# A change to a kernel

A Trainium2 kernel in Tile. Each change is traced through the code before it is run; then its result is given, and at the end why.

## The inputs

From the reference program:

~~~python
D_MODEL = 1024
BATCH = 1
SEQ = 512
DEPTH = 2
CHUNK = 64
HEAD_DIM = 64
ATT_HEADS = 6
ATT_WIDTH = ATT_HEADS * HEAD_DIM
ATT_LEFT_CHUNKS = 8
ATT_BAND = (ATT_LEFT_CHUNKS + 1) * CHUNK
REL_CLIP = 128
CONV_WIDTH = D_MODEL // 4
CONV_KERNEL = 31
RET_HEADS = 6
RET_WIDTH = RET_HEADS * HEAD_DIM
D_MIX = ATT_WIDTH + CONV_WIDTH + RET_WIDTH
D_IN = 3 * ATT_WIDTH + 2 * CONV_WIDTH + 4 * RET_WIDTH
SPLITS = (ATT_WIDTH, 2 * ATT_WIDTH, 3 * ATT_WIDTH,
          3 * ATT_WIDTH + 2 * CONV_WIDTH,
          3 * ATT_WIDTH + 2 * CONV_WIDTH + RET_WIDTH,
          3 * ATT_WIDTH + 2 * CONV_WIDTH + 2 * RET_WIDTH,
          3 * ATT_WIDTH + 2 * CONV_WIDTH + 3 * RET_WIDTH)
D_FF = 4 * D_MODEL
ROPE_BASE = 10000.0
EPS = 1e-6
NEG_INF = -1e30
MLA_HEADS = 6
MLA_NOPE = 64
MLA_ROPE = 32
MLA_V = 64
MLA_Q_LORA = 256
MLA_KV_LORA = 128
NSA_HEADS = 6
NSA_KV_HEADS = 2
NSA_GROUP = NSA_HEADS // NSA_KV_HEADS
NSA_BRANCHES = 3
CMP_LEN = 32
CMP_STRIDE = 16
CMP_HIDDEN = 128
def setup_inputs(seed=0):
    out = dict(first_inputs(seed))
    for name, value in second_inputs(seed + 1).items():
        if name != "x":
            out[name + "_2"] = value
    return out
def setup_inputs(seed=0):
    import zlib
    import numpy as np
    out = dict(_drawn_inputs(seed))
    spreads = {}
    factors = {'norm_mlp_pre': 2.995,
     'norm_mlp_post': 3.146,
     'conv_ln_g': 3.345,
     'conv_ln_b': 3.552,
     'ffn1_norm_2': 8.0,
     'mix_norm_2': 8.0,
     'mla_q_norm_2': 8.0,
     'mla_kv_norm_2': 8.0,
     'nsa_gate_bias_2': 8.0,
     'nsa_cmp_pos_k_2': 8.0,
     'nsa_cmp_w1_k_2': 3.269,
     'nsa_cmp_w2_k_2': 3.128,
     'nsa_cmp_pos_v_2': 14.96,
     'ffn2_norm_2': 8.0,
     'final_norm_2': 8.167}
    for name, (base, spread) in spreads.items():
        noise = np.random.default_rng([zlib.crc32(name.encode()), seed]).standard_normal(out[name].shape)
        drawn = base * np.exp(spread * noise) if base else spread * noise
        out[name] = __import__('jax').numpy.asarray(drawn.astype(out[name].dtype))
    for name, factor in factors.items():
        out[name] = (out[name] * factor).astype(out[name].dtype)
    return out
~~~

## The kernel

This version passes the check below. Parts that the changes do not touch are left out, as marked.

~~~python
from contextlib import ExitStack
import numpy as np
import concourse.bacc as bacc
import concourse.bass as bass
import concourse.tile as tile
from concourse import mybir
from concourse.bass_utils import run_bass_kernel_spmd
from concourse.masks import make_identity
F32 = mybir.dt.float32
F32R = mybir.dt.float32r
I32 = mybir.dt.int32
AF = mybir.ActivationFunctionType
ALU = mybir.AluOpType
AX = mybir.AxisListType
PSUM = bass.MemoryType.PSUM
T = 512
D = 1024
KD = D // 128
NEG = -1e30
EPS = 1e-6
HALVES = ((0, 256), (256, 512))
FULL = ((0, 512),)
# ... lines 23 to 30 left out
RAW_BUFS = 3
W_BUFS = 4
AHEAD = 2
SLOTS = 50
MIX1 = dict(b=6, v=8, c=2)
MIX2 = dict(b=6, v=4, w=4, c=2, x=1)
FFN = dict(a=26)
BANKS = dict(d=2, s=2, t=2, o=2)
LAGS = dict(rq=(1,), rk=(1,), nq=(1,), kc=(1,), ks=(1,), kw=(1,))
# ... lines 40 to 44 left out
CONV_STEP = 2
# ... lines 46 to 63 left out
    cq, ckv, kr, nq, kc, vc, ks, vs, kw, vw, gate, sq, sk, sv = off[:14]
# ... lines 65 to 86 left out
    def __init__(self):
        self.chunks, self.pos, self.seq = [], {}, []
    def add(self, blocks):
        cur = None
        for key, width, src in blocks:
            if cur is None or cur[0] + width > 1024:
                cur = [0, []]
                self.chunks.append(cur)
            self.pos[key] = (len(self.chunks) - 1, cur[0], width)
            cur[1].append((cur[0], src))
            cur[0] += width
    def lin(self, name, l, kname, cols):
        self.add(((kname, l, k), len(cols), (name, l, np.arange(128 * k, 128 * k + 128), cols)) for k in range(KD))
class Blank:
    def __getattr__(self, name):
        return self
    def __call__(self, *args, **kwargs):
        return self
    __getitem__ = __enter__ = __call__
    def __exit__(self, *args):
        return False
# ... lines 108 to 110 left out
    def weave(a, b, lead):
        out = list(a[:lead])
        for i in range(max(len(a) - lead, len(b))):
            out += list(b[i:i + 1]) + list(a[lead + i:lead + i + 1])
        return out
# ... lines 116 to 134 left out
    def down(key, name, l, part):
        p.add((key + (l, f, o), 128, (name, l, rr(f), rr(o))) for o in range(8) for f in range(*part))
# ... lines 137 to 175 left out
def _pack_weights(chunks, inputs):
    w = np.zeros((len(chunks), 128, 1024), np.float32)
    for i, (n, parts) in enumerate(chunks):
        for off, (name, l, rows, cols) in parts:
            m = inputs[name][l]
            ok = cols >= 0
            if ok.all() and (np.diff(cols) == 1).all() and (np.diff(rows) == 1).all():
                b = m[rows[0]:rows[-1] + 1, cols[0]:cols[-1] + 1]
                w[i, :, off:off + len(cols)] = b
# ... lines 185 to 189 left out
VEC = {}
def _vec_cols():
    n = 0
    def put(key, cols):
        nonlocal n
        VEC[key] = (n, cols)
        n += cols
# ... lines 197 to 211 left out
NVEC = _vec_cols()
def _pack_vec(inp):
    v = np.zeros((128, NVEC), np.float32)
    def put(key, a):
        o, n = VEC[key]
        v[:, o:o + n] = a
# ... lines 218 to 234 left out
def _bias_master(rel_bias):
    p = np.arange(128)[:, None]
    c = np.arange(512)[None, :]
    idx = np.clip(p + 384 - c, -128, 128) + 128
    m = rel_bias[:, :, idx]
    m[:, :, np.broadcast_to((c >= 448) & (p < 64), idx.shape)] = NEG
    return np.ascontiguousarray(m.astype(np.float32, copy=False))
def _tables():
# ... lines 243 to 245 left out
    half = 32
# ... lines 247 to 259 left out
        ret[h // 2, 2, r] = c64 * gk
        ret[h // 2, 3, r] = s64 * gk
    tabs["ret"] = ret
    def rope(rot):
        h = rot // 2
        fr = (f(500000.0) ** (-np.arange(h, dtype=f) / f(h))).astype(f)
        a = (pos[None, :] * fr[:, None]).astype(f).astype(np.float64)
        return np.concatenate([np.cos(a)] * 2, 0), np.concatenate([-np.sin(a), np.sin(a)], 0)
    c, s = rope(16)
    nc_, ns = np.ones((128, T)), np.zeros((128, T))
    for g in range(2):
        nc_[64 * g:64 * g + 16] = c
        ns[64 * g:64 * g + 16] = s
    c, s = rope(32)
    tabs["rope"] = np.stack([nc_, ns, np.concatenate([c, s, c, s], 0)])
    q = np.arange(128)[:, None]
    k = np.arange(512)[None, :]
    tabs["causal"] = np.where(k - 384 > q, -NEG, 0.0)
    qq = np.arange(T).reshape(4, 128).T[:, :, None, None]
    b = np.arange(32)[None, None, None, :]
    ok = (16 * b + 31 <= qq) & (b < 31)
    tabs["cmpm"] = np.broadcast_to(np.where(ok, 0.0, -NEG), (128, 4, 6, 32)).reshape(128, 768)
    tabs["cmpv"] = (np.arange(T).reshape(4, 128).T >= 31).astype(f)
    return {k: np.ascontiguousarray(v, dtype=f) for k, v in tabs.items()}
CONSTS = ("ident", "one1", "m256", "m64", "tri", "neg1", "identr", "smask", "vec", "cmpv")
class Normed:
    def __init__(self, prog):
        self.hi, self.lo = ([prog.R(n) for _ in range(KD)] for n in ("hh", "hl"))
        self.rb, self.rt = prog.S(s="rb"), prog.SM("rt")
class Prog:
    def __init__(self, nc, tc, es, A, out, plan):
        self.nc, self.tc, self.A, self.out, self.plan = nc, tc, A, out, plan
        P = lambda n, b, **k: es.enter_context(tc.tile_pool(name=n, bufs=b, **k))
        self.cst = P("cst", 1)
        self.small = P("small", 24)
        self.rawp = P("raw", RAW_BUFS)
        self.wp = P("wts", W_BUFS)
        self.slots = P("s", SLOTS)
        self.dram = P("dram", 8, space=bass.MemoryType.DRAM)
        self.pools = {}
        self.ps = {t: P("ps_" + t, b, space=PSUM) for t, b in BANKS.items()}
        self.n = 0
        self.turn = 0
        self.eng = ENG0
        self.cur, self.loaded, self.live = -1, 0, {}
        self.record = not plan.seq
        if not self.record:
            self.consts()
        else:
            self.__dict__.update(dict.fromkeys(CONSTS, nc))
            self.ones = dict.fromkeys((1024, 256, 128), nc)
    def phase(self, name, **bufs):
        es = ExitStack()
        self.pools = {t: es.enter_context(self.tc.tile_pool(name=self.nm(name + t), bufs=b)) for t, b in bufs.items()}
        return es
    def nm(self, s):
        self.n += 1
        return f"{s}_{self.n}"
    def S(self, dt=F32, s="t"):
        return self.slots.tile([128, 512], dt, tag="s", name=self.nm(s))
    def R(self, s="r"):
        return self.S(F32R, s)
    def AR(self, s="a"):
        return self.pools["a"].tile([128, 512], F32R, tag="a", name=self.nm(s))
    def big(self, dt=F32, s="big"):
        return self.pools["b"].tile([128, 1280], dt, tag="b", name=self.nm(s))
    def V(self, s="v"):
        return self.pools["v"].tile([128, 384], F32, tag="v", name=self.nm(s))
    def W(self, s="w"):
        return self.pools["w"].tile([128, 256], F32, tag="w", name=self.nm(s))
    def SM(self, s="sm"):
        return self.small.tile([128, 32], F32, tag="sm", name=self.nm(s))
    def bank(self, t, w):
        return self.ps[t].tile([128, w], F32, tag=t, name=self.nm("p" + t))
    def pd(self, w=512):
        return self.bank("d", w)
    def psc(self, w=512):
        return self.bank("s", w)
    def ptr(self, w=512):
        return self.bank("t", w)
    def po(self, w=512):
        return self.bank("o", w)
    def pf(self, w=512):
        turns = "".join(t * b for t, b in BANKS.items())
        self.turn = (self.turn + 1) % len(turns)
        return self.bank(turns[self.turn], w)
    def consts(self):
        nc, A = self.nc, self.A
        def c(nm, shape, dt=F32):
            return self.cst.tile(shape, dt, tag=nm, name=nm)
        self.ident = c("ident", [128, 128])
        make_identity(nc, self.ident)
        self.ones = {}
        for d in (1024, 256, 128):
            self.ones[d] = c(f"ones{d}", [128, 1])
            nc.vector.memset(self.ones[d], 1.0 / d)
        self.one1 = c("one1", [128, 1])
        nc.vector.memset(self.one1, 1.0)
        self.m256 = c("m256", [128, 128])
        nc.vector.memset(self.m256, 1.0 / 256)
        self.m64 = c("m64", [128, 128])
        nc.vector.memset(self.m64, 0.0)
        nc.vector.memset(self.m64[0:64, 0:64], 1.0 / 64)
        nc.vector.memset(self.m64[64:128, 64:128], 1.0 / 64)
        self.tri = c("tri", [128, 128], F32R)
        nc.gpsimd.memset(self.tri.bitcast(F32), -1.0)
        nc.gpsimd.affine_select(self.tri, self.tri, pattern=[[-1, 128]], compare_op=ALU.is_ge,
                                fill=0.0, base=0, channel_multiplier=1)
        self.neg1 = c("neg1", [128, 128], F32R)
        nc.gpsimd.memset(self.neg1.bitcast(F32), -1.0)
        self.identr = c("identr", [128, 128], F32R)
        nc.vector.tensor_copy(self.identr, self.ident)
        self.smask = c("smask", [128, 128], F32R)
        nc.gpsimd.memset(self.smask.bitcast(F32), NEG)
        nc.gpsimd.affine_select(self.smask, self.smask, pattern=[[-1, 128]], compare_op=ALU.is_ge,
                                fill=0.0, base=0, channel_multiplier=1)
        self.vec = c("vec", [128, NVEC])
        nc.sync.dma_start(self.vec, A["vec"])
        self.cmpv = c("cmpv", [128, 4])
        nc.sync.dma_start(self.cmpv, A["cmpv"])
    def v(self, key, l, j=0, n=1):
        o, _ = VEC[key, l]
        return self.vec[:, o + j:o + j + n]
    def chunk(self, c):
        nc, seq = self.nc, self.plan.seq
        recent = seq[max(0, self.cur + 1 - W_BUFS):self.cur + 1]
        if c not in recent:
            self.cur += 1
            if self.record:
                seq.append(c)
            assert seq[self.cur] == c
        while self.loaded < min(self.cur + 1 + AHEAD, len(seq)):
            i = seq[self.loaded]
            self.loaded += 1
            n = self.plan.chunks[i][0]
            raw = self.rawp.tile([128, 1024], F32, tag="raw", name=self.nm("raw"))
            nc.sync.dma_start(raw[:, :n], self.A["w"][i][:, :n])
            h = self.wp.tile([128, 1024], F32R, tag="wh", name=self.nm("wh"))
            lo = self.wp.tile([128, 1024], F32R, tag="wl", name=self.nm("wl"))
            nc.scalar.activation(h[:, :n], raw[:, :n], AF.Copy)
            eng = nc.gpsimd if self.eng["wlo"] == "g" else nc.vector
            eng.tensor_tensor(lo[:, :n], raw[:, :n], h[:, :n].bitcast(F32), op=ALU.subtract)
            self.live[i] = (h, lo, raw)
        return self.live[c]
    def blk(self, key):
        c, o, w = self.plan.pos[key]
        h, lo, _ = self.chunk(c)
        return h[:, o:o + w], lo[:, o:o + w]
    def blk_raw(self, key):
        c, o, w = self.plan.pos[key]
        return self.chunk(c)[2][:, o:o + w]
    def dense(self, ps, keys, rh, rl, t0=0, t1=512, first=True, last=True):
        mm, n = self.nc.tensor.matmul, len(keys)
        for j, key in enumerate(keys):
            h, lo = self.blk(key)
            mm(ps, h, rh[j][:, t0:t1], start=first and j == 0, stop=False)
            mm(ps, h, rl[j][:, t0:t1], start=False, stop=False)
            mm(ps, lo, rh[j][:, t0:t1], start=False, stop=last and j == n - 1)
    def lin(self, name, l, hd, bank=None):
        ps = (bank or self.pd)()
        self.dense(ps, [(name, l, k) for k in range(KD)], hd.hi, hd.lo)
        return ps
    def lin_tok(self, name, l, hd, width, tt, banks, sink):
        mm = self.nc.tensor.matmul
        ps = {t: b(width) for t, b in zip(tt, banks)}
        for k in range(KD):
            wh, wl = self.blk((name, l, k))
            for t in tt:
                s = slice(128 * t, 128 * t + 128)
                mm(ps[t], hd.hi[k][:, s], wh, start=k == 0, stop=False)
                mm(ps[t], hd.lo[k][:, s], wh, start=False, stop=False)
                mm(ps[t], hd.hi[k][:, s], wl, start=False, stop=k == KD - 1)
        for t in tt:
            sink(t, ps[t], hd.rt[:, t:t + 1])
    def scaled(self, ps, hd, s="sc"):
        t = self.S(s=s)
        self.nc.vector.tensor_tensor(t, ps, hd.rb, op=ALU.mult)
        return t
    def open_mix(self, tok, names, l, hd, sink, halves):
        name, width = tok
        ps = [self.pd() for _ in names]
        for t0, t1 in HALVES if halves else FULL:
            self.lin_tok(name, l, hd, width, range(t0 // 128, t1 // 128), (self.psc, self.ptr) * 2, sink)
            for p, nm in zip(ps, names):
                self.dense(p[:, t0:t1], [(nm, l, k) for k in range(KD)], hd.hi, hd.lo, t0, t1)
        return ps
    def copy(self, kind, dst, src, scale=None):
        nc, e = self.nc, self.eng[kind]
        if e == "a":
            nc.scalar.activation(dst, src, AF.Identity, scale=1.0 if scale is None else scale)
        elif scale is None:
            (nc.vector if e == "v" else nc.gpsimd).tensor_copy(dst, src)
        else:
            (nc.vector if e == "v" else nc.gpsimd).tensor_scalar(dst, src, scale, None, op0=ALU.mult)
    def hi(self, dst, src, scale=1.0):
        self.nc.scalar.activation(dst, src, AF.Copy, scale=scale)
    def lo(self, dst, src, hi, scale=None):
        if scale is None:
            self.nc.vector.tensor_tensor(dst, src, hi.bitcast(F32), op=ALU.subtract)
        else:
            self.nc.vector.scalar_tensor_tensor(dst, src, scale, hi.bitcast(F32), op0=ALU.mult, op1=ALU.subtract)
    def split(self, src, scale=None, s="sp"):
        h, l = self.R(s + "h"), self.R(s + "l")
        self.hi(h, src, 1.0 if scale is None else scale)
        self.lo(l, src, h, scale)
        return h, l
    def movings(self, src, scale=None):
        lo, out = self.R("ml"), []
        for half in range(2):
            a, b = slice(64 * half, 64 * half + 64), slice(64 - 64 * half, 128 - 64 * half)
            m = self.R("mh")
            self.hi(m[a], src[a], 1.0 if scale is None else scale)
            self.copy("mh", m[b], src[a], scale)
            self.lo(lo[a], src[a], m[a], scale)
            out.append((m, lo, a))
        return out
    def qk(self, ps, st, mv, c, stop=True):
        m, lo, a = mv
        self.nc.tensor.matmul(ps, st, m[:, c], start=True, stop=False)
        self.nc.tensor.matmul(ps, st[a], lo[a, c], start=False, stop=stop)
    def still(self, src, half, scale=None):
        a, b = slice(64 * half, 64 * half + 64), slice(64 - 64 * half, 128 - 64 * half)
        s = self.R("st")
        self.hi(s[a], src[a], 1.0 if scale is None else scale)
        self.lo(s[b], src[a], s[a], scale)
        return s
    def rstd(self, pc, n):
        nc = self.nc
        v, y, a = (self.SM(x)[:, :n] for x in "vya")
        yi = y.bitcast(I32)
        nc.vector.tensor_scalar(v, pc, EPS, None, op0=ALU.add)
        nc.vector.tensor_scalar(yi, v.bitcast(I32), 1, None, op0=ALU.logical_shift_right)
        nc.vector.tensor_scalar(yi, yi, -1, 0x5F3759DF, op0=ALU.mult, op1=ALU.add)
        for _ in range(3):
            nc.vector.tensor_tensor(a, y, y, op=ALU.mult)
            nc.vector.scalar_tensor_tensor(a, a, -0.5, v, op0=ALU.mult, op1=ALU.mult)
            nc.vector.scalar_tensor_tensor(y, a, 1.5, y, op0=ALU.add, op1=ALU.mult)
        return y
    def bcast_rows(self, y, nt, g, bank=None):
        nc = self.nc
        bt = self.S(s="bt")
        nc.vector.tensor_copy(
            bt[:, :nt * 128].rearrange("p (n r) -> p n r", n=nt * g),
            y.rearrange("p (n o) -> p n o", o=1).to_broadcast([128, nt * g, 128 // g]))
        rb = (bank or self.ptr)(nt * 128)
        for t in range(nt):
            s = slice(128 * t, 128 * t + 128)
            nc.tensor.transpose(rb[:, s], bt[:, s], self.ident)
        return rb
    def mean_rstd(self, accs, d, t0=0, t1=512, bank=None):
        nc, nt = self.nc, (t1 - t0) // 128
        pc = (bank or self.ptr)(nt)
        for t in range(nt):
            for i, acc in enumerate(accs):
                nc.tensor.matmul(pc[:, t:t + 1], acc[:, t0 + 128 * t:t0 + 128 * t + 128], self.ones[d],
                                 start=i == 0, stop=i == len(accs) - 1)
        return self.rstd(pc, nt)
    def rms_bcast(self, accs, d, t0=0, t1=512, bank=None):
        return self.bcast_rows(self.mean_rstd(accs, d, t0, t1, bank), (t1 - t0) // 128, 1, bank)
    def add_sq(self, acc, x, first):
        nc = self.nc
        if first:
            nc.scalar.activation(acc, x, AF.Square)
            return
        t = self.S(s="sq")
        w = t[:, :acc.shape[-1]]
        nc.scalar.activation(w, x, AF.Square)
        nc.gpsimd.tensor_tensor(acc, acc, w, op=ALU.add)
    def gained(self, x, g, hd, k, t0=0, t1=512):
        s, g = slice(t0, t1), g[:, k:k + 1]
        self.nc.scalar.activation(hd.hi[k][:, s], x[:, s], AF.Identity, scale=g)
        self.nc.vector.scalar_tensor_tensor(hd.lo[k][:, s], x[:, s], g, hd.hi[k][:, s].bitcast(F32),
                                            op0=ALU.mult, op1=ALU.subtract)
    def factor(self, hd, accs, t0=0, t1=512):
        nc, a, b = self.nc, t0 // 128, t1 // 128
        y = self.mean_rstd(accs, 1024, t0, t1, self.po)
        nc.vector.tensor_copy(hd.rt[:, a:b], y)
        nc.scalar.activation(hd.rb[:, t0:t1], self.bcast_rows(y, b - a, 1, self.po), AF.Copy)
    def softmax(self, scores, master, gate=None, negated=True):
        nc = self.nc
        st = self.SM("st")
        P = self.big(s="P")
        P = [P[:, o:o + 128 * (qt + 1)] for qt, o in enumerate((0, 128, 384, 768))]
        for qt in range(4):
# ... lines 544 to 565 left out
        for qt in range(4):
            self.copy(f"nm{qt}", P[qt], P[qt], r[:, qt:qt + 1])
        return self.transpose_p(P)
    KOFF = (0, 512, 896, 1152)
    def key_parts(self, t):
        return [t[:, o:o + 512 - 128 * kt] for kt, o in enumerate(self.KOFF)]
    def transpose_p(self, P):
        nc = self.nc
        out = self.big(s="pt")
        for kts in ((0,), (1,), (2, 3)):
            pt, o = self.ptr(), 0
            for kt in kts:
                for qt in range(kt, 4):
                    nc.tensor.transpose(pt[:, o:o + 128], P[qt][:, 128 * kt:128 * kt + 128], self.ident)
                    o += 128
            a = self.KOFF[kts[0]]
            self.copy(f"pt{kts[0]}", out[:, a:a + o], pt[:, :o])
        return self.key_parts(out)
    def pipeline(self, jobs):
        going = []
        def advance():
            for entry in list(going):
                kind, job, stage, wait = entry
                if wait:
                    entry[3] -= 1
                elif next(job, self) is self:
                    going.remove(entry)
                else:
                    entry[2:] = stage + 1, (LAGS.get(kind, ()) + (0,) * 32)[stage + 1]
# ... lines 595 to 598 left out
        while going:
            advance()
    def pv(self, po, v, o, pts, start=True, stop=True):
        for kt in range(4):
            for i, pt in enumerate(pts):
                a = 64 * i
                self.nc.tensor.matmul(po[a:a + 64, 128 * kt:512], v[kt][:, o + a:o + a + 64], pt[kt],
                                      start=start and kt == 0, stop=stop and kt == 3, skip_group_check=True)
    def mix1(self, l, hd, halves):
        nc, A = self.nc, self.A
        mm = nc.tensor.matmul
        mix = {}
        rv, av = {}, {}
        def v_sink(dst):
            def sink(t, ps, r):
                dst[t] = self.V("v")
                self.copy("av", dst[t], ps, r)
            return sink
# ... lines 617 to 668 left out
        def gate_ret(p):
            ps = self.lin(("w_in", "rg", p), l, hd)
            g, th = self.scaled(ps, hd), self.S(s="th")
            nc.scalar.activation(th, g, AF.Tanh, scale=0.5)
            nc.vector.scalar_tensor_tensor(th, th, 1.0, g, op0=ALU.add, op1=ALU.mult)
            yield
            y = ys.pop(p)
            nc.vector.scalar_tensor_tensor(y, y, 0.5, th, op0=ALU.mult, op1=ALU.mult)
            mix[5 + p] = self.split(y, s="mr")
        th, cy = {}, {}
        def conv_gate(p):
            ps = self.lin(("w_in", "cg", p), l, hd)
            th[p] = self.scaled(ps, hd)
            nc.scalar.activation(th[p], th[p], AF.Tanh, scale=0.5)
            nc.vector.scalar_tensor_tensor(th[p], th[p], 1.0, hd.rb, op0=ALU.add, op1=ALU.mult)
            yield
        def conv_in(p):
            ps = self.lin(("w_in", "ca", p), l, hd)
            y = cy[p] = self.pools["c"].tile([128, 544], F32, tag="cy", name=self.nm("cy"))
            nc.gpsimd.memset(y[:, 0:30], 0.0)
            nc.vector.scalar_tensor_tensor(y[:, 30:542], ps, 0.5, th.pop(p), op0=ALU.mult, op1=ALU.mult)
            yield
# ... lines 691 to 726 left out
        def values():
            self.lin_tok(("w_in", "av"), l, hd, 384, range(4), (self.pd, self.pd, self.psc, self.ptr), v_sink(av))
            yield
        aq, ak = {}, {}
        def att_q(p):
            ps = self.lin(("w_in", "aq", p), l, hd)
            ps = self.scaled(ps, hd)
            aq[p] = [self.still(ps, i, 0.125) for i in range(2)]
            yield
        def att_k(p):
            ps = self.lin(("w_in", "ak", p), l, hd)
            ak[p] = self.movings(self.scaled(ps, hd))
            yield
        def attention(p, half):
            q, k = aq[p][half], ak[p][half]
            master = self.S(s="mst")
            nc.sync.dma_start(master, A["bias"][l, 2 * p + half])
            def scores(qt, ps):
                self.qk(ps, q[:, 128 * qt:128 * qt + 128], k, slice(0, 128 * (qt + 1)))
            pts[p, half] = yield from self.softmax(scores, master, negated=False)
# ... lines 747 to 753 left out
        def out(o):
            ps = self.pd()
            self.dense(ps, [("wo1", l, k, o) for k in WOUT1_A], [mix[k][0] for k in WOUT1_A],
                       [mix[k][1] for k in WOUT1_A])
            f.append(self.S(s="f"))
            nc.scalar.activation(f[o], ps, AF.Copy)
            yield
# ... lines 761 to 767 left out
        before = iter(())
# ... lines 769 to 783 left out
        def sink(o, ps, t0, t1):
            s = slice(t0, t1)
            nc.vector.tensor_tensor(f[o][:, s], ps, f[o][:, s], op=ALU.add)
            if o < 7:
                self.add_sq(acc[:, s], f[o][:, s], o == 0)
            else:
                nc.scalar.activation(last[:, s], f[o][:, s], AF.Square)
# ... lines 791 to 804 left out
    def residual2(self, xs, scale, g_next, final=False):
# ... lines 806 to 808 left out
        def sink(o, ps, t0, t1):
            s = slice(t0, t1)
            nc.vector.scalar_tensor_tensor(xs[o][:, s], ps, scale, xs[o][:, s], op0=ALU.mult, op1=ALU.add)
            if not final:
                self.gained(xs[o], g_next, hd, o, t0, t1)
            self.add_sq(acc[:, s], xs[o][:, s], o == 0)
# ... lines 815 to 827 left out
        return sink, done, hd
    def ffn(self, parts, head, names, l, hd, evict, partial):
        act = {}
        n = len(parts)
# ... lines 832 to 845 left out
        def down(i, last=False):
            fs = range(*parts[i])
            args = (lambda o: [(("d", names[0]), l, f, o) for f in fs]), [act[f][0] for f in fs], [act[f][1] for f in fs]
            if last:
                return args
            for o in range(8):
                ps = self.pf()
                self.dense(ps, args[0](o), *args[1:])
                partial(i, o, ps)
            for f in fs:
                del act[f]
# ... lines 857 to 871 left out
            def evict(ps):
                r = self.S(s="relu")
                nc.vector.scalar_tensor_tensor(r, ps, 0.0, hd.rb, op0=ALU.max, op1=ALU.mult)
                nc.scalar.activation(r, r, AF.Square)
                h, lo = self.act("ah"), self.act("al")
                self.hi(h, r)
                self.lo(lo, r, h)
                return h, lo
            def partial(i, o, ps):
                if i == 0:
                    f[o] = self.S(s="f")
                    nc.scalar.activation(f[o], ps, AF.Copy)
                else:
                    nc.vector.tensor_tensor(f[o], ps, f[o], op=ALU.add)
# ... lines 886 to 889 left out
    def ffn2(self, i, l, xs, hd, g_after, head, final=False):
        nc = self.nc
        def evict(pg, pu):
            g, u, th, h, lo = self.scaled(pg, hd), self.S(s="u"), self.S(s="th"), self.act("ah"), self.act("al")
            nc.vector.scalar_tensor_tensor(u, pu, 0.5, hd.rb, op0=ALU.mult, op1=ALU.mult)
            nc.scalar.activation(th, g, AF.Tanh, scale=0.5)
            nc.vector.scalar_tensor_tensor(g, th, 1.0, g, op0=ALU.add, op1=ALU.mult)
            nc.vector.tensor_tensor(g, g, u, op=ALU.mult)
            self.hi(h, g)
            self.lo(lo, g, h)
            return h, lo
        def partial(_, o, ps):
            nc.vector.scalar_tensor_tensor(xs[o], ps, 0.5, xs[o], op0=ALU.mult, op1=ALU.add)
# ... lines 903 to 908 left out
    def mix2(self, l, hd, xs, kept):
# ... lines 910 to 914 left out
        def stick_in(nm, p):
            opened[p][nm[2]] = self.lin(("w_in_2", nm, p), l, hd)
            self.stick_side(opened[p], nm[2], hd)
            yield
        def values():
            nx["v"] = {}
            self.lin_tok(("w_in_2", "nv"), l, hd, 256, range(4), (self.pd, self.pd, self.po, self.po),
                         self.values_to(nx["v"]))
            yield
        def out(o):
            if o == 0:
                for j in range(8):
                    xs[j] = self.S(s="x")
                    nc.sync.dma_start(xs[j], kept[j])
            ps = self.pd()
            self.dense(ps, [("wo2", l, k, o) for k in WOUT2_A], [mix[k][0] for k in WOUT2_A],
                       [mix[k][1] for k in WOUT2_A])
            nc.vector.tensor_tensor(xs[o], ps, xs[o], op=ALU.add)
            yield
        kinds = dict(
# ... lines 935 to 937 left out
            misc=lambda: self.misc(l, hd, cx), mla=lambda h: self.mla_head(l, cx, mix, h),
            nq=lambda p: self.nsa_in(l, hd, nx, "nq", p), kc=lambda: self.nsa_in(l, hd, nx, "kc"),
            vc=lambda: self.nsa_in(l, hd, nx, "vc"), ks=lambda: self.nsa_in(l, hd, nx, "ks"),
            kw=lambda: self.nsa_in(l, hd, nx, "kw"), nv=values, cw1=lambda nm: self.compress(l, nx, nm),
# ... lines 942 to 945 left out
    def values_to(self, dst):
        def sink(t, ps, r):
            dst[t] = self.W("v")
            self.copy("sv", dst[t], ps, r)
        return sink
    def stick_side(self, opened, nm, hd):
        ps = self.scaled(opened[nm], hd)
        opened[nm] = [self.still(ps, half) for half in range(2)] if nm == "k" else self.movings(ps, 0.125)
    def stick(self, hd, mix, sv, p, opened):
        nc = self.nc
        mm = nc.tensor.matmul
# ... lines 957 to 960 left out
        po = self.po()
        sp = [[self.key_parts(self.big(F32R, "sp")) for _ in "hl"] for _ in range(2)]
        def first(kt):
            n, zs = 512 - 128 * kt, []
            for half in range(2):
                ps = (self.psc, self.ptr)[half]()
                z = ps[:, :n]
                self.qk(z, ks[half][:, 128 * kt:128 * kt + 128], qs[half], slice(128 * kt, 512))
                e = self.S(s="e")[:, :n]
                i = nc.scalar.activation(e, z, AF.Abs)
                if p == 0 and kt == 3 and half == 0:
                    with self.tc.issue_after(i.ins):
                        i = nc.scalar.preload_act_table_set("natural_log_exp_and_others")
                    with self.tc.issue_after(i.ins):
                        nc.scalar.activation(e, e, AF.Exp, scale=-1.0)
                else:
                    nc.scalar.activation(e, e, AF.Exp, scale=-1.0)
                nc.scalar.activation(e, e, AF.Ln, bias=self.one1)
                nc.vector.scalar_tensor_tensor(e, z, 0.0, e, op0=ALU.max, op1=ALU.add)
                nc.gpsimd.affine_select(e[:, 0:128], e[:, 0:128], pattern=[[1, 128]], compare_op=ALU.is_gt,
                                        fill=0.0, base=0, channel_multiplier=-1)
                h, lo = sp[half][0][kt], sp[half][1][kt]
                self.copy("sph", h, e)
                self.lo(lo, e, h)
                zs.append(ps)
            return zs
        def second(kt, zs):
            n = 512 - 128 * kt
            for half, ps in enumerate(zs):
                for j in range(3, kt - 1, -1):
                    w = self.tri if j == kt else self.neg1
                    for t in sp[half]:
                        mm(ps[:, 128 * (j - kt):n], w, t[j], start=False, stop=False, skip_group_check=True)
                mm(ps[:, 0:128], self.identr, self.smask, start=False, stop=True, skip_group_check=True)
                a[kt, half] = self.S(s="a")[:, :n]
                self.last_exp = nc.scalar.activation(a[kt, half], ps[:, :n], AF.Exp)
        def third(kt):
            for half in range(2):
                r = slice(64 * half, 64 * half + 64)
                o = 128 * p + 64 * half
                mm(po[r, 128 * kt:512], sv[kt][:, o:o + 64], a.pop((kt, half)), start=kt == 3, stop=kt == 0,
                   skip_group_check=True)
        a, zs = {}, first(3)
        for kt in (2, 1, 0):
            yield
            nxt = first(kt)
            if kt < 2:
                third(kt + 2)
            second(kt + 1, zs)
            zs = nxt
        yield
        third(1)
        second(0, zs)
        yield
        third(0)
        mix[6 + p] = self.split(po, s="ms")
    def latent(self, l, hd, cx, nm, i=None):
        nc = self.nc
        key = (nm,) if i is None else (nm, i)
        ps = self.lin(("w_in_2",) + key, l, hd)
        t = self.scaled(ps, hd)
# ... lines 1022 to 1029 left out
        rb = self.rms_bcast([acc], 128 * len(raw), bank=self.po)
        gain = "mla_kv_norm_2" if i is None else "mla_q_norm_2"
        out = cx[nm] = []
        for j, t in enumerate(raw):
            nc.vector.scalar_tensor_tensor(t, t, self.v(gain, l, j), rb, op0=ALU.mult, op1=ALU.mult)
            out.append(self.split(t, s="cn"))
    def misc(self, l, hd, cx):
# ... lines 1037 to 1041 left out
        ps = self.scaled(self.lin(("w_in_2", "misc"), l, hd), hd)
# ... lines 1043 to 1048 left out
        gt = self.S(s="gt")
        with self.tc.issue_after(self.last_exp.ins):
            nc.scalar.activation(gt, ps, AF.Tanh, bias=hb[:, 0:1], scale=0.5)
        nc.vector.tensor_tensor(t1[64:96], t1[64:96], t2[64:96], op=ALU.add)
        self.hi(kp[64:96], t1[64:96])
        self.lo(kpl[64:96], t1[64:96], kp[64:96])
        yield
        pgt = self.ptr()
        for t in range(4):
            s = slice(128 * t, 128 * t + 128)
            nc.tensor.transpose(pgt[:, s], gt[:, s], self.ident)
        cx["gates"] = self.pools["c"].tile([128, 4, 18], F32, tag="gates", name=self.nm("gates"))
        nc.vector.tensor_scalar(cx["gates"], pgt.rearrange("p (t c) -> p t c", t=4)[:, :, 96:114], 0.5, 0.5,
                                op0=ALU.mult, op1=ALU.add)
    def mla_values(self, l, cx):
        mm = self.nc.tensor.matmul
# ... lines 1065 to 1067 left out
        for t in range(4):
            ps = self.pd(384)
            s = slice(128 * t, 128 * t + 128)
            mm(ps, ckv[0][:, s], wh, start=True, stop=False)
            mm(ps, ckv[1][:, s], wh, start=False, stop=False)
            mm(ps, ckv[0][:, s], wl, start=False, stop=True)
            v.append(self.V("v"))
            self.copy("uv", v[t], ps)
        cx["k"] = {}
        yield
    def mla_head(self, l, cx, mix, hh):
        nc = self.nc
        mm = nc.tensor.matmul
        p, half = divmod(hh, 2)
        cq, rope, v = cx["cq"], cx["rope"], cx["v"]
        if half == 0:
            pk = self.pd()
            self.dense(pk, [("ukv_k", l, p)], [cx["ckv"][0][0]], [cx["ckv"][0][1]])
            for i in range(2):
                h, lo = self.R("kh"), self.R("kl")
                r = slice(64 * i, 64 * i + 64)
                self.hi(h[0:64], pk[r])
                self.lo(lo[0:64], pk[r], h[0:64])
                for t, kp in zip((h, lo), cx["kp"]):
                    nc.sync.dma_start(t[64:96].bitcast(F32), kp[64:96].bitcast(F32))
# ... lines 1093 to 1102 left out
        scale = -(96 ** -0.5)
        self.hi(qh[0:96], t1[0:96], scale)
        self.lo(ql[0:96], t1[0:96], qh[0:96], scale)
        yield
        def scores(qt, ps):
            n, s = 128 * (qt + 1), slice(128 * qt, 128 * qt + 128)
            mm(ps, qh[0:96, s], kh[0:96, :n], start=True, stop=False)
            mm(ps, qh[0:96, s], kl[0:96, :n], start=False, stop=False)
            mm(ps, ql[0:96, s], kh[0:96, :n], start=False, stop=True)
        cx["pt", half] = yield from self.softmax(scores, cx["master"])
        yield
# ... lines 1114 to 1118 left out
    def nsa_in(self, l, hd, nx, nm, p=None):
        nc, A = self.nc, self.A
        if not nx:
# ... lines 1122 to 1124 left out
            for t in (nx["ct"], nx["sn"]):
                nc.gpsimd.tensor_tensor(t, t, hd.rb, op=ALU.mult)
        ps = self.lin(("w_in_2", nm) + (() if p is None else (p,)), l, hd)
        if nm == "vc":
            raw = self.scaled(ps, hd)
            yield
        else:
            raw = self.S(s="raw")
            self.copy("raw", raw, ps)
            sw = self.S(s="sw")
            nc.gpsimd.memset(sw, 0.0)
            for a, b in ((0, 8), (8, 0), (64, 72), (72, 64)):
                nc.sync.dma_start(sw[a:a + 8], raw[b:b + 8])
            yield
            nc.vector.tensor_tensor(raw, raw, nx["ct"], op=ALU.mult)
            nc.gpsimd.tensor_tensor(sw, sw, nx["sn"], op=ALU.mult)
            nc.vector.tensor_tensor(raw, raw, sw, op=ALU.add)
        if nm == "nq":
# ... lines 1143 to 1146 left out
        else:
            nat = self.split(raw, s="nat")
            o, _ = VEC["pos_" + nm[0], l]
            pos = self.vec[:, o:o + 16]
            x = nx["x"][nm[0]] = self.pools["x"].tile([128, 2, 2, 512], F32R, tag="x", name=self.nm("xs"))
            for i in range(2):
                for g in range(2):
# ... lines 1154 to 1156 left out
                    if i == 0:
                        self.hi(x[:, i, g, 496:512], pos)
                    else:
                        self.lo(x[:, i, g, 496:512], pos, x[:, 0, g, 496:512])
    def compress(self, l, nx, nm):
        nc = self.nc
        mm = nc.tensor.matmul
# ... lines 1164 to 1174 left out
        nc.vector.tensor_copy(b, h[:, 31:32])
        nc.vector.tensor_scalar(h, h, b, None, op0=ALU.add)
        nc.vector.tensor_tensor(t, h, h, op=ALU.mult)
        nc.vector.tensor_scalar(t, t, 0.044715, 1.0, op0=ALU.mult, op1=ALU.add)
        nc.vector.tensor_tensor(t, t, h, op=ALU.mult)
        nc.scalar.activation(t, t, AF.Tanh, scale=float(np.sqrt(2.0 / np.pi)))
        nc.vector.scalar_tensor_tensor(g, t, 1.0, h, op0=ALU.add, op1=ALU.mult)
        nc.vector.tensor_scalar(g, g, 0.5, None, op0=ALU.mult)
        yield
    def compressed(self, l, nx, nm):
        nc = self.nc
        mm = nc.tensor.matmul
        w = nx.pop("w" + nm)
        g = w[:, 192:256]
        if nm == "k":
            gh = self.R("gh")
            self.hi(gh[:, 0:64], g)
            self.lo(gh[:, 64:128], g, gh[:, 0:64])
            wh, wl = self.blk(("cw2k", l))
            pk = self.ptr(64)
            mm(pk, wh, gh[:, 0:64], start=True, stop=False)
            mm(pk, wh, gh[:, 64:128], start=False, stop=False)
            mm(pk, wl, gh[:, 0:64], start=False, stop=True)
            kc = nx["kc"] = self.R("kc")
            self.hi(kc[:, 0:64], pk)
            self.lo(kc[:, 64:128], pk, kc[:, 0:64])
        else:
            nc.vector.tensor_copy(w[:, 256:384].rearrange("p (c j) -> p c j", c=2),
                                  g.rearrange("p (c j) -> p c j", c=1).to_broadcast([128, 2, 64]))
            pv = self.ptr(64)
            mm(pv, w[:, 256:384], self.blk_raw(("cw2v", l))[:, 0:64], start=True, stop=True)
            vc = self.S(s="vc")
            nc.gpsimd.memset(vc, 0.0)
            vc = nx["vc"] = vc[:, 0:256].rearrange("p (n c) -> p n c", n=2)
            for cp in range(2):
                for gr in range(2):
                    r = slice(64 * cp + 32 * gr, 64 * cp + 32 * gr + 32)
                    nc.vector.tensor_copy(vc[r, cp, 64 * gr:64 * gr + 64], pv[r])
        yield
    def compressed_attention(self, nx, cx):
        nc, A = self.nc, self.A
        mm = nc.tensor.matmul
        q, kc, gates = nx["q"], nx["kc"], cx["gates"]
        ss = []
        for i in range(2):
            s = self.S(s="cm")
            nc.sync.dma_start(s[:, 0:384], A["cmpm"][:, 384 * i:384 * i + 384])
            ps = self.psc(384)
            for j in range(2):
                qt = 2 * i + j
                for p in range(3):
                    for g in range(2):
                        o = ps[:, 192 * j + 64 * p + 32 * g:192 * j + 64 * p + 32 * g + 32]
                        w = q[p, g][:, 128 * qt:128 * qt + 128]
                        mm(o, w, kc[:, 32 * g:32 * g + 32], start=True, stop=False)
                        mm(o, w, kc[:, 64 + 32 * g:64 + 32 * g + 32], start=False, stop=True)
            st = self.SM("cst")
            s3 = s[:, 0:384].rearrange("p (n b) -> p n b", b=32)
            bc = lambda a: a.rearrange("p (n o) -> p n o", o=1).to_broadcast([128, 12, 32])
            nc.vector.tensor_tensor(s[:, 0:384], ps, s[:, 0:384], op=ALU.add)
            nc.vector.tensor_reduce(st[:, 0:12], s3, axis=AX.X, op=ALU.min)
            nc.vector.tensor_tensor(s3, s3, bc(st[:, 0:12]), op=ALU.subtract)
            nc.scalar.activation(s[:, 0:384], s[:, 0:384], AF.Exp, scale=-1.0)
            nc.vector.tensor_reduce(st[:, 12:24], s3, axis=AX.X, op=ALU.add)
            st2 = self.SM("cst2")
            nc.vector.reciprocal(st2[:, 0:12], st[:, 12:24])
            for j in range(2):
                qt = 2 * i + j
                gq = gates[:, qt, :].rearrange("p (g r b) -> p r g b", g=2, r=3)[:, :, :, 0]
                r6 = st2[:, 6 * j:6 * j + 6]
                r3 = r6.rearrange("p (r g) -> p r g", r=3)
                nc.vector.tensor_tensor(r3, r3, gq, op=ALU.mult)
                nc.vector.tensor_scalar(r6, r6, self.cmpv[:, qt:qt + 1], None, op0=ALU.mult)
            nc.vector.tensor_tensor(s3, s3, bc(st2[:, 0:12]), op=ALU.mult)
            ss.append(s)
        yield
        cp = nx["cp"] = self.big(s="cp")
        nc.gpsimd.memset(cp[64:128, 512:1024], 0.0)
        for i in range(2):
            pt = self.ptr()
            for j in range(2):
                c = slice(128 * j, 128 * j + 128)
                nc.tensor.transpose(pt[:, c], ss[i][:, 192 * j:192 * j + 128], self.ident)
                c = slice(256 + 128 * j, 384 + 128 * j)
                nc.tensor.transpose(pt[0:64, c], ss[i][:, 192 * j + 128:192 * j + 192], self.ident)
            a, b = slice(256 * i, 256 * i + 256), slice(512 + 256 * i, 768 + 256 * i)
            nc.scalar.activation(cp[:, a], pt[:, 0:256], AF.Copy)
            nc.scalar.activation(cp[0:64, b], pt[0:64, 256:512], AF.Copy)
    def nsa_head(self, nx, cx, mix, p, br, g):
        mm = self.nc.tensor.matmul
        q, k, v = nx["q"][p, g], nx[br][g], nx["v"]
        def scores(qt, ps):
            self.qk(ps, q[:, 128 * qt:128 * qt + 128], k, slice(0, 128 * (qt + 1)))
        nx["pt", br, g] = yield from self.softmax(scores, cx["master"], cx["gates"][:, :, 3 * (3 * g + p) + 1 + br])
        yield
        if g == 0:
            return
        if br == 0:
            nx["po"] = self.po()
            mm(nx["po"], nx["vc"][:, p % 2, :], nx["cp"][:, 512 * (p // 2):512 * (p // 2) + 512], start=True, stop=False,
               skip_group_check=True)
        self.pv(nx["po"], v, 128 * br, [nx.pop(("pt", br, i)) for i in range(2)], False, br == 1)
        if br == 1:
            mix[3 + p] = self.split(nx["po"], s="mn")
    def layer2(self, l, xs, hd, g_after, final):
        nc = self.nc
        hd = self.ffn2(1, l, xs, hd, self.v("mix_norm_2", l, 0, 8), 0 if l else HEAD2)
        with self.phase("mixb", **MIX2):
            self.eng = ENG2
            kept = []
            for t in xs:
                kept.append(self.dram.tile([128, 512], F32, tag="xd", name=self.nm("xd")))
# ... lines 1287 to 1292 left out
    def run(self):
# ... lines 1294 to 1301 left out
        hd = self.layer1(0, xs, hd, self.v("norm_mix_pre", 1, 0, 8), False)
        hd = self.layer1(1, xs, hd, self.v("ffn1_norm_2", 0, 0, 8), True)
        hd = self.layer2(0, xs, hd, self.v("ffn1_norm_2", 1, 0, 8), False)
        self.layer2(1, xs, hd, self.v("final_norm_2", 0, 0, 8), True)
def _arrays(inputs, plan):
    t = _tables()
    return {
        "w": _pack_weights(plan.chunks, inputs),
        "vec": _pack_vec(inputs),
        "bias": _bias_master(inputs["attn_rel_bias"]),
        "x": np.ascontiguousarray(inputs["x"][0].T.reshape(KD, 128, T)),
        **t,
    }
def kernel(**inputs):
# ... lines 1316 to 1319 left out
    A = {k: nc.dram_tensor(f"in_{k}", v.shape, mybir.dt.from_np(v.dtype), kind="ExternalInput").ap()
         for k, v in arrays.items()}
    out = nc.dram_tensor("out", (KD, 128, T), F32, kind="ExternalOutput").ap()
# ... lines 1323 to 1328 left out
~~~

## The check

Each version is built for the chip and then run in the instruction-level simulator with its race detector on. The run must end, and the outputs must be finite and agree with the reference within bounds. A version can fail by a data race, a semaphore race, a deadlock, NaN or inf, wrong values, a read of memory that it has not written, or a refusal by the build. The simulator fills memory that was never written with NaN and refuses most reads of bytes that still belong to an earlier tile. Tile gives a tile its slot at its first write; tiles of one tag take their slots in the order in which the code first writes them, while other ready work may be reordered; a deadlock over slots is found when the kernel is built. The race detector takes semaphore waits and drains, with what follows from them, as order. Queue order serves between TensorE's matmuls and transposes, except in the row-tile case below; on another engine it does not order a compute instruction's write after an earlier compute instruction's read, whatever the distance. It also counts as data races, when nothing orders them, two engines on one PSUM bank and 32-partition quadrant, reads included; two matmuls from different row tiles of one tiling mode into one bank and quadrant; and two Pool instructions in which different Q7 cores both read or both write the same 16 partitions, the cores being counted from each operand's start partition. A wait on an engine's compute instruction covers its earlier compute instructions. Most reads of SBUF or PSUM bytes last written under another tensor's name are refused, padding included.

## Change 1, to the kernel above

~~~diff
--- before.py
+++ after.py
@@ -281,7 +281,7 @@
     tabs["cmpm"] = np.broadcast_to(np.where(ok, 0.0, -NEG), (128, 4, 6, 32)).reshape(128, 768)
     tabs["cmpv"] = (np.arange(T).reshape(4, 128).T >= 31).astype(f)
     return {k: np.ascontiguousarray(v, dtype=f) for k, v in tabs.items()}
-CONSTS = ("ident", "one1", "m256", "m64", "tri", "neg1", "identr", "smask", "vec", "cmpv")
+CONSTS = ("ident", "one1", "m256", "m64", "tri", "neg1", "vec", "cmpv")
 class Normed:
     def __init__(self, prog):
         self.hi, self.lo = ([prog.R(n) for _ in range(KD)] for n in ("hh", "hl"))
@@ -367,12 +367,6 @@
                                 fill=0.0, base=0, channel_multiplier=1)
         self.neg1 = c("neg1", [128, 128], F32R)
         nc.gpsimd.memset(self.neg1.bitcast(F32), -1.0)
-        self.identr = c("identr", [128, 128], F32R)
-        nc.vector.tensor_copy(self.identr, self.ident)
-        self.smask = c("smask", [128, 128], F32R)
-        nc.gpsimd.memset(self.smask.bitcast(F32), NEG)
-        nc.gpsimd.affine_select(self.smask, self.smask, pattern=[[-1, 128]], compare_op=ALU.is_ge,
-                                fill=0.0, base=0, channel_multiplier=1)
         self.vec = c("vec", [128, NVEC])
         nc.sync.dma_start(self.vec, A["vec"])
         self.cmpv = c("cmpv", [128, 4])
@@ -990,10 +984,12 @@
                 for j in range(3, kt - 1, -1):
                     w = self.tri if j == kt else self.neg1
                     for t in sp[half]:
-                        mm(ps[:, 128 * (j - kt):n], w, t[j], start=False, stop=False, skip_group_check=True)
-                mm(ps[:, 0:128], self.identr, self.smask, start=False, stop=True, skip_group_check=True)
-                a[kt, half] = self.S(s="a")[:, :n]
-                self.last_exp = nc.scalar.activation(a[kt, half], ps[:, :n], AF.Exp)
+                        mm(ps[:, 128 * (j - kt):n], w, t[j], start=False, stop=j == kt and t is sp[half][1],
+                           skip_group_check=True)
+                w = a[kt, half] = self.S(s="a")[:, :n]
+                self.last_exp = nc.scalar.activation(w, ps[:, :n], AF.Exp)
+                nc.gpsimd.affine_select(w[:, 0:128], w[:, 0:128], pattern=[[1, 128]], compare_op=ALU.is_gt,
+                                        fill=0.0, base=0, channel_multiplier=-1)
         def third(kt):
             for half in range(2):
                 r = slice(64 * half, 64 * half + 64)
@@ -1196,8 +1192,9 @@
             mm(pk, wh, gh[:, 64:128], start=False, stop=False)
             mm(pk, wl, gh[:, 0:64], start=False, stop=True)
             kc = nx["kc"] = self.R("kc")
-            self.hi(kc[:, 0:64], pk)
-            self.lo(kc[:, 64:128], pk, kc[:, 0:64])
+            c, w = (t[:, :n].rearrange("p (g c b) -> p g c b", g=2, b=32) for t, n in ((kc, 128), (pk, 64)))
+            self.hi(c[:, :, 0], w[:, :, 0])
+            self.lo(c[:, :, 1], w[:, :, 0], c[:, :, 0])
         else:
             nc.vector.tensor_copy(w[:, 256:384].rearrange("p (c j) -> p c j", c=2),
                                   g.rearrange("p (c j) -> p c j", c=1).to_broadcast([128, 2, 64]))
@@ -1219,19 +1216,21 @@
         for i in range(2):
             s = self.S(s="cm")
             nc.sync.dma_start(s[:, 0:384], A["cmpm"][:, 384 * i:384 * i + 384])
-            ps = self.psc(384)
             for j in range(2):
                 qt = 2 * i + j
+                ps = (self.psc, self.ptr)[j](384)
                 for p in range(3):
                     for g in range(2):
-                        o = ps[:, 192 * j + 64 * p + 32 * g:192 * j + 64 * p + 32 * g + 32]
-                        w = q[p, g][:, 128 * qt:128 * qt + 128]
-                        mm(o, w, kc[:, 32 * g:32 * g + 32], start=True, stop=False)
-                        mm(o, w, kc[:, 64 + 32 * g:64 + 32 * g + 32], start=False, stop=True)
+                        o = 128 * p + 64 * g
+                        mm(ps[:, o:o + 64], q[p, g][:, 128 * qt:128 * qt + 128], kc[:, 64 * g:64 * g + 64],
+                           start=True, stop=True)
+                parts = ps.rearrange("p (n c b) -> p c n b", c=2, b=32)
+                w = s[:, 192 * j:192 * j + 192].rearrange("p (n b) -> p n b", b=32)
+                for c in range(2):
+                    nc.vector.tensor_tensor(w, parts[:, c], w, op=ALU.add)
             st = self.SM("cst")
             s3 = s[:, 0:384].rearrange("p (n b) -> p n b", b=32)
             bc = lambda a: a.rearrange("p (n o) -> p n o", o=1).to_broadcast([128, 12, 32])
-            nc.vector.tensor_tensor(s[:, 0:384], ps, s[:, 0:384], op=ALU.add)
             nc.vector.tensor_reduce(st[:, 0:12], s3, axis=AX.X, op=ALU.min)
             nc.vector.tensor_tensor(s3, s3, bc(st[:, 0:12]), op=ALU.subtract)
             nc.scalar.activation(s[:, 0:384], s[:, 0:384], AF.Exp, scale=-1.0)
~~~

### Trace

1. Inventory, in diff order.
- `CONSTS` loses `identr` and `smask`, and `consts()` no longer builds them (two [128, 128] tiles, 512 B per partition each, in `cst`).
- In `stick.second`, the mask matmul into `ps[:, 0:128]` goes. The stop flag moves to the last `tri` matmul. After the Exp, an in-place GpSimd `affine_select` acts on the first 128 columns of the `a` tile (tag "s").
- In `compressed`, `kc` columns 0:128 change from [hi 64 | lo 64] to (g, c, b), that is hi 32 and lo 32 per group.
- In `compressed_attention`, one `psc(384)` per `i` becomes `psc` for j=0 and `ptr` for j=1. Twelve pairs of 32-column matmuls become twelve single 64-column matmuls. Vector adds each 32-column part into `s`.

2. Do the removed constants have readers left? The printed readers were the mask matmul alone, and it is gone. In the recording pass, names in `CONSTS` become blanks; no printed line asks for the two names. Some lines of `softmax`, `stick` and others are left out, and nothing is assumed of them. SBUF use falls by 1 KiB per partition.

3. Does the new mask keep the same places? The old `smask` kept NEG where p − c >= 0 and held 0 elsewhere, and `identr` passed it through to the same places, so exp gave 0 for key p >= query c. The new select has pattern `[[1, 128]]`, `channel_multiplier=-1`, `is_gt`, so it keeps where c − p > 0 and fills 0.0 elsewhere. At p=0, c=0 the value is 0 and is filled. At p=0, c=1 it is kept. At p=127 nothing is kept. The two sets are equal.

4. Accumulation and stop flags, by hand.
- kt=3: n=128, j=3 only. `sp[half][0]` gives stop False and `sp[half][1]` gives stop True.
- kt=2: n=256. j=3 writes `ps[:, 128:256]` twice, then j=2 writes `ps[:, 0:256]` twice and closes on the second.
- kt=0: j=3 starts at column 384, then 256, then 128, then 0:512.

`t is sp[half][1]` compares list objects: `key_parts` returns a list, and `for t in sp[half]` hands out those same objects. `qk` began that bank with `start=True` and closed its group with the default `stop=True`; these matmuls add onto it under `skip_group_check=True`, and no start flag intervenes in that bank. The closing matmul now spans 0:n, all that the Exp reads.

5. What does the Exp see in masked places before the select? There `first` zeroed `e`, so `sp` is 0 for every key p' >= p >= c of the diagonal block. `tri` sums only those keys, and later blocks begin at column 128. So `ps` holds the bare logit z, with no softplus subtracted. Before the change, NEG made it 0. Now it is exp(z), which overflows fp32 only for z above about 88. z comes from `movings(ps, 0.125)` against `still(ps, half)`, both scaled by `mix_norm_2`, which the inputs multiply by 8. The base draw of that gain and of `w_in_2` is not printed, so z cannot be bounded. An infinity would be replaced by the fill, as a select does not multiply, and the output would stay finite. It would still be an infinity on the way. This stays open as a risk, not a certainty.

6. Unmasked places: exp of z minus softplus of z minus further softplus terms is at most about 1, as before.

7. Ordering of the new Pool instruction. ScalarE writes `w`, Pool reads and writes `w[:, 0:128]`, and `third` reads the whole tile on TensorE. All three go through the same tile, so Tile places the waits. The select reads and writes partitions 0 to 127 from start 0, so core k stays on its own 16 partitions against the neighbouring selects from `first`. The operand is SBUF; PSUM, which the Trainium skill's page "PSUM — Partial Sum Buffer" forbids to GpSimd, is not touched. The `a` tile is F32 and still first written by the Exp, so tag order "s" is unchanged. `self.last_exp` still names the ScalarE instruction that `misc` reads through `.ins`.

8. `compressed`: `kc[:, :128]` as (g=2, c=2, b=32); `pk[:, :64]` as (g=2, c=1, b=32). `c[:, :, 0]` and `w[:, :, 0]` are both [128, 2, 32]. Group 0: hi to 0:32, lo to 32:64. Group 1: hi to 64:96, lo to 96:128. `lo` subtracts `c[:, :, 0].bitcast(F32)`, same element size, from one PSUM input. Does rebinding `w` harm `g = w[:, 192:256]`? `g` is last used at `self.lo(gh[:, 64:128], g, ...)`, which stands earlier. All 128 columns are written before any reader.

9. `compressed_attention` indexing. `o = 128 * p + 64 * g` runs 0, 64, 128, 192, 256, 320, ending at 384, inside one bank of 512 fp32. The moving operand `kc[:, 64 * g:64 * g + 64]` is that group's hi and lo. `parts` splits the columns as n=2p+g, c, b. The target `s[:, 192 * j + 32 * n]` equals the old 192j + 64p + 32g. `parts[:, c]` and `w` are [128, 6, 32]. Both additions together give q·hi + q·lo + mask, the old sum. The mask is 0 or +1e30, finite. Each Vector add has one PSUM tensor and one SBUF tensor, which that PSUM page permits.

10. Flags in that bank: every matmul has start and stop True on disjoint columns. Start clears bits, not data, and nothing accumulates later, so the six results survive.

11. Bank slots. Could the extra `ptr` hang? Across a yield, `stick` holds one `psc` and one `ptr` (`zs`) of two each. For i=0, j=0 a `psc` is filled, read by two adds and freed; j=1 does so with a `ptr`; i=1 repeats. No tile of this stage is held across another allocation of its tag, and its adds depend on nothing from `stick`. One free bank per tag is enough. The transposes after the yield already take two `ptr` in turn. No cycle forms.

12. Weighing. The mask set, layout, indices, flags, ordering and slots all close. The riskiest new access is the Exp on unmasked diagonal logits followed by the in-place select. Its order closes with the shared tile `w`, and its value with `fill=0.0`. What remains is a possible intermediate infinity if logits exceed 88, which the printed lines do not establish. The forecast is a pass, with an infinity on the way as the main alternative.

Verdict before the run: it passes the check (chance of passing: 66 in 100).

### Result

The version produced NaN or inf.

~~~text
NonfiniteError: dt.float32@ps_2307_13357_set:[[512, 128], [1, 128]]_acted has 714 nonfinite elements, 4.35791015625%
~~~

## Trying a fix

Step 5: `ps_2307_13357` bears a `psc` name; [[512, 128], [1, 128]] fits `ps[:, :n]` at kt=3, half 0. The 714 nonfinite activation results (4.35791015625%) fit the unguarded masked Exp. Its input needs a finite ceiling before Exp; the later select then removes those places.

~~~diff
--- before.py
+++ after.py
@@ -988,5 +988,6 @@
                            skip_group_check=True)
                 w = a[kt, half] = self.S(s="a")[:, :n]
-                self.last_exp = nc.scalar.activation(w, ps[:, :n], AF.Exp)
+                nc.vector.tensor_scalar(w, ps[:, :n], 60.0, None, op0=ALU.min)
+                self.last_exp = nc.scalar.activation(w, w, AF.Exp)
                 nc.gpsimd.affine_select(w[:, 0:128], w[:, 0:128], pattern=[[1, 128]], compare_op=ALU.is_gt,
                                         fill=0.0, base=0, channel_multiplier=-1)
~~~

The ceiling of 60 keeps every Exp result near 1e26 at most, and the select fills the masked ones with 0.0. Unmasked log weights lie near or below 0, so they pass unchanged. The tile `w` keeps its place in tag order, with Vector now its first writer, and needs no extra slot. `last_exp` remains a ScalarE instruction. The new risk is a fault in the compressed-attention rewrite that this stop hid, or altered scheduling. Chance of passing: 86 in 100.

The patched version passed the check.

The run confirms that a ceiling before the Exp removes the nonfinite results, with the select left after it; the patched version was not run on a chip. The patch cures the overflow: masked logits stay finite and still end at 0.0. It gives up the Exp's direct read of PSUM for a Vector pass over all `n` columns, though the masked places lie in the first 128.

## Why change 1 failed

The rule that decides, taken from the message, is that a nonfinite value in an activation's result is refused, even if a later instruction would overwrite it. Before the change, `smask` brought the masked logits to about -1e30 ahead of the Exp, which then gave 0.

On a chip the harm is unclear: `fill=0.0` covers every masked place, but the outcome rests on how the Pool select treats an infinity, which no run here shows.

The trace in hindsight. Step 5 found the cause, then left it at "`z` cannot be bounded", and step 12 forecast a pass. That the fill hides the value in the output was no defence under this check.

An estimate was available. The printed factor for `mix_norm_2` is 8.0. Assuming a base gain near 1 and weights of spread 1/sqrt(1024), neither printed, q and k have spread about 8. A dot product over 64 dimensions then has spread 8 · 8 · 8 = 512, and the 0.125 in `self.movings(ps, 0.125)` makes it 64. The fp32 limit of about 88.7 is about 1.4 spreads, so roughly 8% of the 8256 masked logits of a diagonal block overflow; the observed 714 are about 8.6%.

Step 3 showed that the two masks cover the same places, but the changed order against the Exp was what mattered. The patched version keeps that order and bounds the Exp's input instead. The trace named no second fault, and the run of the patched version showed none.

To carry over. When a causal mask moves from before an Exp to after it, estimate the size of the unmasked logits in the masked places from the input factors and the head size; under this check an overflow fails even if a select would overwrite it.
